# A change to a kernel

A Trainium2 kernel in Tile for eight cores. Each change is traced through the code before it is run; then its result is given, and at the end why.

## The inputs

From the reference program:

~~~python
D_MODEL = 1024
BATCH = 1
SEQ = 1024
DEPTH = 2
N_META = 16
D_MIX = 1024
FOURIER_HEADS = 4
FOURIER_HEAD_DIM = 64
D_FOURIER = FOURIER_HEADS * FOURIER_HEAD_DIM
POOL_WINDOWS = (2, 4, 8, 16)
N_POOL_GROUPS = 4
POOL_GROUP_DIM = 64
D_POOL = N_POOL_GROUPS * POOL_GROUP_DIM
MLA_HEADS = 4
QK_NOPE_DIM = 128
QK_ROPE_DIM = 64
V_HEAD_DIM = 128
D_ATTN = MLA_HEADS * V_HEAD_DIM
Q_LORA_RANK = 384
KV_LORA_RANK = 256
ROPE_THETA = 10000.0
QUERY_BLOCK = 128
NORM_EPS = 1e-6
IN_SIZES = (D_FOURIER, D_FOURIER, D_POOL, D_POOL, Q_LORA_RANK, KV_LORA_RANK, QK_ROPE_DIM, D_ATTN)
D_IN = 2 * D_FOURIER + 2 * D_POOL + Q_LORA_RANK + KV_LORA_RANK + QK_ROPE_DIM + D_ATTN
kernel_name = "hymba_fnet_pool_mla_encoder"
_drawn_inputs = setup_float32
def setup_float32(seed: int = 0) -> dict:
    key = jax.random.key(0)
    ks = jax.random.split(key, 13)
    f32 = jnp.float32
    nrm = lambda k, shape, fan: jax.random.normal(k, shape, f32) * (fan ** -0.5)
    return {
        "x": jax.random.normal(ks[0], (BATCH, SEQ, D_MODEL), f32),
        "meta_tokens": jax.random.normal(ks[1], (N_META, D_MODEL), f32),
        "norm_w": 1.0 + 0.02 * jax.random.normal(ks[2], (DEPTH, D_MODEL), f32),
        "w_in": nrm(ks[3], (DEPTH, D_MODEL, D_IN), D_MODEL),
        "fourier_w": nrm(ks[4], (DEPTH, FOURIER_HEADS, FOURIER_HEAD_DIM, FOURIER_HEAD_DIM), FOURIER_HEAD_DIM),
        "pool_w": nrm(ks[5], (DEPTH, N_POOL_GROUPS, POOL_GROUP_DIM, POOL_GROUP_DIM), POOL_GROUP_DIM),
        "pool_scale": 1.0 + 0.02 * jax.random.normal(ks[6], (DEPTH, D_POOL), f32),
        "q_norm_w": 1.0 + 0.02 * jax.random.normal(ks[7], (DEPTH, Q_LORA_RANK), f32),
        "w_uq": nrm(ks[8], (DEPTH, Q_LORA_RANK, MLA_HEADS * (QK_NOPE_DIM + QK_ROPE_DIM)), Q_LORA_RANK),
        "kv_norm_w": 1.0 + 0.02 * jax.random.normal(ks[9], (DEPTH, KV_LORA_RANK), f32),
        "w_ukv": nrm(ks[10], (DEPTH, KV_LORA_RANK, MLA_HEADS * (QK_NOPE_DIM + V_HEAD_DIM)), KV_LORA_RANK),
        "w_out": nrm(ks[11], (DEPTH, D_MIX, D_MODEL), D_MIX),
        "final_norm_w": 1.0 + 0.02 * jax.random.normal(ks[12], (D_MODEL,), f32),
    }
def setup_float32(seed=0):
    import zlib
    import numpy as np
    out = dict(_drawn_inputs(seed))
    spreads = {}
    factors = {'norm_w': 4.224,
     'pool_scale': 7.785,
     'q_norm_w': 8.0,
     'kv_norm_w': 8.0,
     'final_norm_w': 2.888}
    for name, (base, spread) in spreads.items():
        noise = np.random.default_rng([zlib.crc32(name.encode()), seed]).standard_normal(out[name].shape)
        drawn = base * np.exp(spread * noise) if base else spread * noise
        out[name] = __import__('jax').numpy.asarray(drawn.astype(out[name].dtype))
    for name, factor in factors.items():
        out[name] = (out[name] * factor).astype(out[name].dtype)
    return out
def setup_inputs():
    return {k: jnp.asarray(v).astype(jnp.bfloat16) for k, v in setup_float32(0).items()}
~~~

## The kernel

This version passes the check below.

~~~python
import numpy as np
import concourse.bass as bass
from concourse import mybir
from concourse.libnrt import CoreAddress, get_dma_mask_from_physical, logical_to_physical_core_id
F16 = mybir.dt.float16
F32 = mybir.dt.float32
BF = mybir.dt.bfloat16
AF = mybir.ActivationFunctionType
ALU = mybir.AluOpType
AX = mybir.AxisListType.X
G8 = [list(range(8))]
P = 128
NM = 16
N1 = 144
L = 1040
KD = 8
EPS = 1e-6
SCALE = 192.0 ** -0.5
OUT_S = 8.0
H_S = 1.0 / 16.0
MR = P - NM
GRP = [(0, 1, 2), (3, 4, 5), (6, 7)]
def input_shard_spec():
    return {"x": (None, ("core_a", "core_b", "hbm"), None)}
def _tables():
    pos = np.arange(L)
    tab = np.zeros((8, P, 9, 2, N1), np.float64)
    cs = np.zeros((8, P, N1), np.float64)
    band = np.zeros((8, P, 4, 3, N1), np.float64)
    inv = 1.0 / (10000.0 ** (np.arange(0, 64, 2) / 64.0))
    full = np.zeros((4, L, L))
    for g, w in enumerate((2, 4, 8, 16)):
        for t in range(L):
            lo, hi = max(0, t - w // 2), min(L, t + w // 2)
            full[g, lo:hi, t] += 1.0 / (hi - lo)
            full[g, t, t] -= 1.0
    for c in range(8):
        own = np.concatenate([NM + 128 * c + np.arange(128), np.arange(NM)])
        for r in range(9):
            rows = NM + 128 * r + np.arange(128) if r < 8 else np.arange(NM)
            ang = 2 * np.pi * ((rows[:, None] * own[None]) % L) / L
            lo = 0 if r < 8 else MR
            tab[c, lo:, r, 0] = np.cos(ang) / 32.0
            tab[c, lo:, r, 1] = np.sin(ang) / 32.0
        a = own[None].astype(np.float64) * inv[:, None]
        cs[c, 0:32] = np.cos(a)
        cs[c, 32:64] = np.cos(a)
        cs[c, 64:96] = -np.sin(a)
        cs[c, 96:128] = np.sin(a)
        edge = np.concatenate([NM + 128 * r + np.r_[0:8, 120:128] for r in range(8)])
        for g in range(4):
            sub = full[g][:, own]
            band[c, :, g, 0] = sub[NM + 128 * c: NM + 128 * c + 128]
            e = sub[edge].copy()
            e[16 * c: 16 * c + 16] = 0.0
            e[0:16, 128:] = sub[edge[0:16], 128:]
            band[c, :, g, 1] = e
            band[c, MR:, g, 2] = sub[:NM]
            if c == 0:
                band[c, :, g, 1][0:16, 128:] = 0.0
            else:
                band[c, :, g, 0][:, 128:] = 0.0
    c64 = 2 * np.pi * ((np.arange(64)[:, None] * np.arange(64)[None]) % 64) / 64
    misc = np.zeros((P, 5, P), np.float64)
    misc[:, 0] = np.eye(P)
    for b in range(2):
        misc[64 * b:64 * b + 64, 1, 64 * b:64 * b + 64] = np.cos(c64)
        misc[64 * b:64 * b + 64, 2, 64 * b:64 * b + 64] = np.sin(c64)
    ii = np.arange(P)
    misc[:, 3] = (ii[:, None] % 64) == (ii[None] % 64)
    misc[:, 4] = 1.0
    h = np.float16
    return (tab.reshape(8 * P, 9 * 2 * N1).astype(h), cs.reshape(8 * P, N1).astype(np.float32),
            band.reshape(8 * P, 4 * 3 * N1).astype(h), misc.reshape(P, 5 * P).astype(h))
def kernel(tc, ins, outs):
    nc = tc.nc
    tab_np, cs_np, band_np, misc_np = _tables()
    tab_d = nc.inline_tensor(tab_np, name="dft_tab")
    cs_d = nc.inline_tensor(cs_np, name="rope_tab")
    band_d = nc.inline_tensor(band_np, name="band_tab")
    misc_d = nc.inline_tensor(misc_np, name="misc_tab")
    from contextlib import ExitStack
    with ExitStack() as es:
        es.enter_context(tc.manual_schedule(engines={mybir.EngineType.PE, mybir.EngineType.SP, mybir.EngineType.DVE, mybir.EngineType.Activation}))
        Body(es, tc, ins, outs, tab_d, cs_d, band_d, misc_d).run()
class Body:
    def __init__(self, es, tc, ins, outs, tab_d, cs_d, band_d, misc_d):
        self.tc, self.nc, self.ins, self.outs = tc, tc.nc, ins, outs
        self.tab_d, self.cs_d, self.band_d, self.misc_d = tab_d, cs_d, band_d, misc_d
        self.cp = es.enter_context(tc.sbuf_pool(name="const", bufs=1))
        self.wp = es.enter_context(tc.sbuf_pool(name="work", bufs=1))
        self.ap = es.enter_context(tc.sbuf_pool(name="attn", bufs=2))
        self.pA = es.enter_context(tc.psum_pool(name="pA", bufs=2))
        self.pB = es.enter_context(tc.psum_pool(name="pB", bufs=4))
    def psA(self, shape, dt=F32, name="A"):
        return self.pA.tile(shape, dt, name=name, tag="A")
    def psB(self, shape, dt=F32, name="B"):
        return self.pB.tile(shape, dt, name=name, tag="B")
    def gated(self, gate, dma):
        if gate is not None:
            self.tc.add_manual_dep(
                dma.ins, gate.ins.name,
                mybir.DependencyInfo(mybir.DependencyClass.Sync, mybir.DependencyReason.DATA),
                reason="keep the gather ahead of this load on the DMA queues")
        return dma
    CH = [(1408, 1728), (0, 256), (1024, 1408), (512, 768), (1728, 2240), (256, 512), (768, 1024)]
    def load_chunk(self, l, i, gate=None):
        nc = self.nc
        a, b = self.CH[i]
        wi = self.ins["w_in"][l].rearrange("(k p) c -> p k c", p=P)
        t = self.cp.tile([P, KD, b - a], BF, name=f"w_in{l}_{a}", tag=f"w_in_{a}")
        self.w_in[l][(a, b)] = t
        self.gated(gate, nc.sync.dma_start(out=t[:], in_=wi[:, :, a:b]))
    def w(self, l, a, n=P):
        for (lo, hi), t in self.w_in[l].items():
            if lo <= a and a + n <= hi:
                return t[:, :, a - lo:a - lo + n]
    def load_early(self, l):
        nc, cp, ins = self.nc, self.cp, self.ins
        self.load_chunk(l, 0)
        self.load_chunk(l, 1)
        t = cp.tile([P, 2, 4, 256], BF, name=f"w_ukv{l}")
        self.w_ukv.append(t)
        nc.sync.dma_start(out=t[:], in_=ins["w_ukv"][l].rearrange("(k p) (h c) -> p k h c", p=P, h=4))
        self.load_chunk(l, 2)
        t = cp.tile([P, 3, 4, 192], BF, name=f"w_uq{l}")
        self.w_uq.append(t)
        nc.sync.dma_start(out=t[:], in_=ins["w_uq"][l].rearrange("(k p) (h c) -> p k h c", p=P, h=4))
        self.load_chunk(l, 3)
    def load_late(self, l, gate):
        nc, cp, ins = self.nc, self.cp, self.ins
        pid = self.pid
        for i in (4, 5, 6):
            self.load_chunk(l, i, gate)
        for b in range(2):
            for nm, t in (("fourier_w", self.fw_raw[l]), ("pool_w", self.pw_bd[l])):
                src = ins[nm][l].rearrange("(j b) c d -> b c j d", b=2)
                self.gated(gate, nc.sync.dma_start(out=t[64 * b:64 * b + 64, :, 64 * b:64 * b + 64], in_=src[b]))
        if l == 0:
            self.gated(gate, nc.sync.dma_start(out=self.band[:], in_=self.band_d[bass.ds(pid * P, P), :].rearrange("p (g r c) -> p g r c", g=4, r=3)))
        t = cp.tile([P, KD, 1024], BF, name=f"w_out{l}")
        self.w_out.append(t)
        wo = ins["w_out"][l].rearrange("(k p) c -> p k c", p=P)
        self.gated(gate, nc.sync.dma_start(out=t[:, 0:4], in_=wo[:, 0:4]))
        self.gated(gate, nc.sync.dma_start(out=t[:, 4:8], in_=wo[:, 4:8]))
    def run(self):
        tc, nc, cp, wp, ap, ins = self.tc, self.nc, self.cp, self.wp, self.ap, self.ins
        self.w_in = [{}, {}]
        self.w_ukv, self.w_uq, self.w_out = [], [], []
        self.fw_raw = [cp.tile([P, 2, P], BF, name=f"fw{l}") for l in range(2)]
        self.pw_bd = [cp.tile([P, 2, P], BF, name=f"pw{l}") for l in range(2)]
        x_sb = cp.tile([P, 1024], BF, name="x_sb")
        m_sb = cp.tile([P, 1024], BF, name="m_sb")
        vec = cp.tile([32, P], BF, name="vec")
        self.misc = misc = cp.tile([P, 5, P], F16, name="misc")
        self.cs = cs = cp.tile([P, N1], F32, name="cs")
        self.tab = cp.tile([P, 9, 2 * N1], F16, name="tab")
        self.band = cp.tile([P, 4, 3, N1], F16, name="band")
        ones_bf = self.ones_bf = cp.tile([P, P], BF, name="ones_bf")
        nc.vector.memset(ones_bf[:], 1.0)
        nc.vector.memset(m_sb[:], 0.0)
        eps1 = self.eps1 = cp.tile([P, 1], F32, name="eps1")
        nc.gpsimd.memset(eps1[:], EPS * H_S * H_S)
        eps2 = cp.tile([P, 1], F32, name="eps2")
        nc.gpsimd.memset(eps2[:], EPS / (OUT_S * OUT_S))
        nc.sync.dma_start(out=x_sb[:], in_=ins["x"][0])
        nc.sync.dma_start(out=misc[:], in_=self.misc_d[:, :].rearrange("p (a b) -> p a b", a=5))
        nc.sync.dma_start(out=m_sb[MR:P], in_=ins["meta_tokens"][:, :])
        vecn = cp.tile([16, P], BF, name="vecn")
        nc.scalar.preload_act_table_set("natural_log_exp_and_others")
        nc.scalar.dma_start(out=vecn[:], in_=ins["norm_w"][:, :].rearrange("l (k p) -> (l k) p", p=P))
        nc.scalar.dma_start(out=vec[0:6], in_=ins["q_norm_w"][:, :].rearrange("l (k p) -> (l k) p", p=P))
        nc.scalar.dma_start(out=vec[6:10], in_=ins["kv_norm_w"][:, :].rearrange("l (k p) -> (l k) p", p=P))
        nc.scalar.dma_start(out=vec[10:14], in_=ins["pool_scale"][:, :].rearrange("l (k p) -> (l k) p", p=P))
        pid0 = nc.scalar.partition_id()
        nc.scalar.dma_start(out=cs[:], in_=self.cs_d[bass.ds(pid0 * P, P), :])
        self.load_early(0)
        self.pid = nc.sync.partition_id()
        for l in range(2):
            nc.gpsimd.memset(self.fw_raw[l][:], 0.0)
            nc.gpsimd.memset(self.pw_bd[l][:], 0.0)
        def warm(n):
            wt = self.psA([P, P], name="warm")
            for i in range(n):
                nc.tensor.matmul(wt[:], ones_bf[:], ones_bf[:], start=True, stop=True)
        warm(24)
        ident = self.ident = misc[:, 0, :]
        self.dup64 = misc[:, 3, :]
        identb = self.identb = cp.tile([P, P], BF, name="identb")
        nc.vector.tensor_copy(identb[:], ident)
        self.ident_h = ident_h = cp.tile([P, P], F16, name="ident_h")
        nc.gpsimd.tensor_scalar(ident_h[:], ident, 1.0 / (H_S * OUT_S), None, op0=ALU.mult)
        self.zeros = cp.tile([P, P], F16, name="zeros")
        nc.gpsimd.memset(self.zeros[:], 0.0)
        self.Pr = [cp.tile([P, 9 * P], F16, name=f"Pr{i}") for i in range(3)]
        self.sms = [cp.tile([P, 4], F32, name=f"sm{i}") for i in range(3)]
        for t in self.Pr:
            nc.gpsimd.memset(t[:, 1024:1024 + MR], 0.0)
        self.qmz = cp.tile([P, 4, P], F16, name="qmz")
        nc.gpsimd.memset(self.qmz[:], 0.0)
        self.qrm = cp.tile([P, P], F16, name="qrm")
        nc.gpsimd.memset(self.qrm[:], 0.0)
        pxs = []
        for g, ds in enumerate(GRP):
            px = self.psB([P, len(ds), N1], name="px")
            for j, d in enumerate(ds):
                nc.tensor.matmul(px[:, j, 0:P], x_sb[:, d * P:(d + 1) * P], identb[:], start=True, stop=True)
                nc.tensor.matmul(px[:, j, P:N1], m_sb[:, d * P:(d + 1) * P], identb[:, MR:P], start=True, stop=True)
            pxs.append(px)
        pv = self.psB([P, 32], BF, name="pv")
        nc.tensor.transpose(pv[:, 0:16], vecn[:], identb[0:16, 0:16])
        vcol = cp.tile([P, 32], F32, name="vcol")
        nc.vector.tensor_copy(vcol[:, 0:16], pv[:, 0:16])
        self.qnw = [vcol[:, 16:19], vcol[:, 19:22]]
        self.kvnw = [vcol[:, 22:24], vcol[:, 24:26]]
        self.psc = cp.tile([P, 4], F32, name="psc")
        def vec_rest():
            pv2 = self.psB([P, 16], BF, name="pv2")
            nc.tensor.transpose(pv2[:, 0:14], vec[0:14, :], identb[0:14, 0:14])
            nc.vector.tensor_copy(vcol[:, 16:30], pv2[:, 0:14])
            nc.vector.tensor_scalar(self.psc[:], vcol[:, 26:30], 1.0 / OUT_S, None, op0=ALU.mult)
        self.vec_rest = vec_rest
        nws = cp.tile([P, 8], F32, name="nws")
        nc.vector.tensor_scalar(nws[:], vcol[:, 0:8], H_S, None, op0=ALU.mult)
        self.nw = [nws, vcol[:, 8:16]]
        self.hT, self.xnT, self.sqx = [], [], []
        self.new_stream(0)
        for g, ds in enumerate(GRP):
            for j, d in enumerate(ds):
                if d % 2:
                    nc.scalar.activation(self.xnT[0][:, d, :], pxs[g][:, j, :], AF.Copy, scale=nws[:, d:d + 1])
                else:
                    nc.vector.tensor_scalar(self.xnT[0][:, d, :], pxs[g][:, j, :], nws[:, d:d + 1], None, op0=ALU.mult)
        for g, ds in enumerate(GRP):
            sl = slice(ds[0], ds[-1] + 1)
            nc.vector.tensor_scalar(self.hT[0][:, sl, :], pxs[g][:], H_S, None, op0=ALU.mult)
            nc.scalar.activation(self.sqx[0][:, sl, :], self.hT[0][:, sl, :], AF.Square)
        warm(24)
        self.pxs = pxs
        self.layer(0)
        self.layer(1)
        pf = self.pf
        fs = cp.tile([P, 4], F32, name="fs")
        o_sb = cp.tile([P, 1024], BF, name="o_sb")
        nc.scalar.activation(o_sb[:], pf[:], AF.Square, scale=1.0 / 32.0, accum_out=fs[:, 0:1])
        nc.scalar.activation(fs[:, 1:2], fs[:, 0:1], AF.Ln, bias=eps2[:])
        nc.scalar.activation(fs[:, 2:3], fs[:, 1:2], AF.Exp, scale=-0.5)
        NQT = 4
        qts = [slice(i * 1024 // NQT, (i + 1) * 1024 // NQT) for i in range(NQT)]
        for sl in qts:
            nc.vector.scalar_tensor_tensor(o_sb[:, sl], pf[:, sl], fs[:, 2:3], self.fnw[:, sl], op0=ALU.mult, op1=ALU.mult)
        gO = self.w_out[0]
        with tc.collective(replica_groups=G8, shared_outs=[gO[:]], sems=NQT) as cc:
            for arm in tc.SwitchCoreId(engines=[mybir.EngineType.Pool]):
                rank = arm.logical % 8
                chip = [logical_to_physical_core_id(arm.logical - rank + r, arm.node_id_4) for r in range(8)]
                root = CoreAddress.from_physical(chip[0])
                if rank:
                    for i, sl in enumerate(qts):
                        cc.remote_dma(gO[:, rank, sl], o_sb[:, sl], remote_sem=cc.sems[i], pid=root.pnc, routing_id=root.rid,
                                      dma_engine_mask=get_dma_mask_from_physical(chip[rank], chip[0]))
                else:
                    cc.wait_entry_barrier(synchronizes=[])
                    inc = sum(bin(get_dma_mask_from_physical(c, chip[0])).count("1") for c in chip[1:])
                    for i, sl in enumerate(qts):
                        cc.wait_inc(cc.sems[i], inc, acquire=[gO[:, 1:8, sl]])
        rows = self.outs[0][0].rearrange("(r p) c -> p r c", p=P)
        nc.sync.dma_start(out=rows[:, 0], in_=o_sb[:])
        for sl in qts:
            nc.sync.dma_start(out=rows[:, 1:8, sl], in_=gO[:, 1:8, sl])
    def new_stream(self, l):
        cp = self.cp
        self.hT.append(cp.tile([P, KD, N1], F16, name=f"hT{l}"))
        self.xnT.append(cp.tile([P, KD, N1], F16, name=f"xnT{l}", tag="xnT"))
        self.sqx.append(cp.tile([P, KD, N1], BF, name=f"sqx{l}", tag="sqx"))
    def norm_group(self, l, ps, ds):
        nc = self.nc
        h, x, sq = self.hT[l], self.xnT[l], self.sqx[l]
        sl = slice(ds[0], ds[-1] + 1)
        nc.vector.scalar_tensor_tensor(h[:, sl, :], ps, OUT_S * H_S, self.hT[0][:, sl, :], op0=ALU.mult, op1=ALU.add)
        for d in ds:
            if d % 3 == 2:
                nc.scalar.activation(x[:, d, :], h[:, d, :], AF.Copy, scale=self.nw[l][:, d:d + 1])
            else:
                nc.vector.tensor_scalar(x[:, d, :], h[:, d, :], self.nw[l][:, d:d + 1], None, op0=ALU.mult)
        nc.scalar.activation(sq[:, sl, :], h[:, sl, :], AF.Square)
    def prep_kr(self, l, eng):
        t = self.wp.tile([P, KD, P], BF, name=f"wkr2{l}")
        eng.tensor_copy(t[:, :, 0:64], self.w(l, 1664, 64))
        eng.tensor_copy(t[:, :, 64:96], self.w(l, 1696, 32))
        eng.tensor_copy(t[:, :, 96:128], self.w(l, 1664, 32))
        return t
    def prep_qr(self, l, eng):
        t = self.wp.tile([P, 3, 4, P], BF, name=f"wqr2{l}")
        w = self.w_uq[l]
        eng.tensor_copy(t[:, :, :, 0:64], w[:, :, :, 128:192])
        eng.tensor_copy(t[:, :, :, 64:96], w[:, :, :, 160:192])
        eng.tensor_copy(t[:, :, :, 96:128], w[:, :, :, 128:160])
        return t
    def layer(self, l):
        tc, nc, cp, wp, ap = self.tc, self.nc, self.cp, self.wp, self.ap
        NQ = N1 if l == 0 else P
        X = self.xnT[l]
        w_ukv, w_uq = self.w_ukv[l], self.w_uq[l]
        misc, cs, ident, ones_bf = self.misc, self.cs, self.ident, self.ones_bf
        psA, psB = self.psA, self.psB
        def warm(o, n):
            o = o[:, 0:P] if len(o.shape) == 2 else o[:, 0, 0:P]
            for _ in range(n):
                nc.tensor.matmul(o, ones_bf[:], ones_bf[:], start=True, stop=True)
        def proj(ps, lhs, n):
            for k in range(KD):
                nc.tensor.matmul(ps, lhs[:, k, :], X[:, k, :n], start=(k == 0), stop=(k == KD - 1))
        def rs(dst, src, tname):
            nc.scalar.activation(dst, src, AF.Ln)
            nc.scalar.activation(dst, dst, AF.Exp, scale=-0.5)
        sK = cp.tile([P, 5, P], F16, name=f"sK{l}")
        sV = cp.tile([P, 512], F16, name=f"sV{l}")
        sF = cp.tile([P, 288], F16, name=f"sF{l}")
        gK = cp.tile([P, 8, 640], F16, name=f"gK{l}", tag="gK")
        gV = cp.tile([P, 8, 512], F16, name=f"gV{l}", tag="gV")
        gF = cp.tile([P, 8, 288], F16, name=f"gF{l}", tag="gF")
        kM = wp.tile([P, 5, NM], F16, name="kM")
        mV = wp.tile([P, 512], F16, name="mV")
        wkr2 = self.prep_kr(l, nc.vector) if l == 0 else self.wkr2
        lk = [self.w(l, 1408), self.w(l, 1536), wkr2]
        lq = [self.w(l, 1024 + j * P) for j in range(3)]
        sq = wp.tile([P, 2, N1], BF, name="sq")
        sqq = wp.tile([P, 3, N1], BF, name="sqq")
        uT = wp.tile([P, 4, N1], F16, name="uT")
        R1 = wp.tile([P, N1], F32, name="R1")
        we = wp.tile([P, N1], F32, name="we")
        Tk = wp.tile([P, N1], F32, name="Tk")
        Tq = wp.tile([P, N1], F32, name="Tq")
        csR = wp.tile([P, N1], F32, name="csR")
        ckn = wp.tile([P, 2, N1], F16, name="ckn")
        cqn = wp.tile([P, 3, N1], F16, name="cqn")
        krp = wp.tile([P, N1], F16, name="krp")
        R1b = R1[:, None, :].to_broadcast([P, 2, N1])
        def stat(o, sqt, m, n):
            for k in range(m):
                nc.tensor.matmul(o, ones_bf[:], sqt[:, k, :n], start=(k == 0), stop=(k == m - 1))
        def q_stats(src):
            nc.vector.scalar_tensor_tensor(Tq[:, :NQ], src, 1.0 / 384.0, we[:, :NQ], op0=ALU.mult, op1=ALU.add)
        def q_norm():
            nc.scalar.activation(Tq[:, :NQ], Tq[:, :NQ], AF.Ln)
            nc.scalar.activation(Tq[:, :NQ], Tq[:, :NQ], AF.Exp, scale=-0.5)
            for k in range(3):
                nc.vector.scalar_tensor_tensor(cqn[:, k, :NQ], pq3[:, k, :NQ], self.qnw[l][:, k:k + 1], Tq[:, :NQ], op0=ALU.mult, op1=ALU.mult)
        p0 = psB([P, 3, N1], name="p_kv")
        pfp = psA([P, 2, 512], name="pfp")
        pf_, pp_ = [pfp[:, i, 0:2 * N1].rearrange("p (a n) -> p a n", a=2) for i in range(2)]
        if l == 0:
            for j in range(3):
                proj(p0[:, j, :], lk[j], N1)
                if j == 0:
                    self.vec_rest()
            nc.scalar.activation(sq[:], p0[:, 0:2, :], AF.Square)
            pms = psB([P, 3, N1], name="pms")
            stat(pms[:, 0, :], self.sqx[l], KD, N1)
            stat(pms[:, 1, :], sq, 2, N1)
        else:
            pq3 = psB([P, 3, N1], name="p_q")
            for t in (p0, pq3):
                nc.tensor.matmul(t[:], self.zeros[:], self.hT[0][:, 0:3, :], start=True, stop=False)
            for k in range(KD):
                for j in range(3):
                    nc.tensor.matmul(p0[:, j, :], lk[j][:, k, :], X[:, k, :], start=False, stop=(k == KD - 1 and j == 2))
                for j in range(3):
                    nc.tensor.matmul(pq3[:, j, :NQ], lq[j][:, k, :], X[:, k, :NQ], start=False, stop=(k == KD - 1 and j == 2))
            nc.scalar.activation(sq[:], p0[:, 0:2, :], AF.Square)
            nc.scalar.activation(sqq[:, :, :NQ], pq3[:, :, :NQ], AF.Square)
            pms = psB([P, 3, N1], name="pms")
            stat(pms[:, 0, :], self.sqx[l], KD, N1)
            stat(pms[:, 1, :], sq, 2, N1)
            stat(pms[:, 2, :NQ], sqq, 3, NQ)
        for j in range(2):
            proj(pf_[:, j, :], self.w(l, j * P), N1)
        nc.vector.tensor_scalar(we[:], pms[:, 0, :], EPS / 1024.0, EPS * EPS * H_S * H_S, op0=ALU.mult, op1=ALU.add)
        nc.vector.scalar_tensor_tensor(Tk[:], pms[:, 1, :], 1.0 / 256.0, we[:], op0=ALU.mult, op1=ALU.add)
        nc.scalar.activation(R1[:], pms[:, 0, :], AF.Ln, scale=1.0 / 1024.0, bias=self.eps1[:])
        nc.scalar.activation(Tk[:], Tk[:], AF.Ln)
        nc.scalar.activation(R1[:], R1[:], AF.Exp, scale=-0.5)
        nc.scalar.activation(Tk[:], Tk[:], AF.Exp, scale=-0.5)
        if l:
            q_stats(pms[:, 2, :NQ])
        nc.vector.tensor_tensor(csR[:], cs[:], R1[:], op=ALU.mult)
        nc.vector.tensor_tensor(krp[:], p0[:, 2, :], csR[:], op=ALU.mult)
        for ct in range(2):
            nc.vector.scalar_tensor_tensor(ckn[:, ct, :], p0[:, ct, :], self.kvnw[l][:, ct:ct + 1], Tk[:], op0=ALU.mult, op1=ALU.mult)
        if l:
            for j in range(2):
                proj(pp_[:, j, :], self.w(l, 512 + j * P), N1)
            nc.vector.tensor_tensor(uT[:, 0:2, :], pf_, R1b, op=ALU.mult)
            nc.vector.tensor_tensor(uT[:, 2:4, :], pp_, R1b, op=ALU.mult)
            q_norm()
        pk = [psB([P, 3, N1], name="pk0"), psB([P, 2, N1], name="pk1")]
        nc.tensor.matmul(pk[1][:, 1, :], self.dup64, krp[:], start=True, stop=True)
        for h in range(4):
            o = pk[h // 3][:, h % 3, :]
            for ct in range(2):
                nc.tensor.matmul(o, w_ukv[:, ct, h, 0:128], ckn[:, ct, :], start=(ct == 0), stop=(ct == 1))
        nc.vector.tensor_copy(sK[:, 0:3, :], pk[0][:, :, 0:P])
        gate = nc.scalar.copy(sK[:, 3:5, :], pk[1][:, :, 0:P])
        if l == 0:
            self.gated(gate, nc.sync.dma_start(out=self.tab[:], in_=self.tab_d[bass.ds(self.pid * P, P), :].rearrange("p (r c) -> p r c", r=9)))
        pvv = psA([P, 2, 512], name="pvv")
        for m in range(2):
            for ct in range(2):
                nc.tensor.matmul(pvv[:, m, :], ckn[:, ct, m * NM:m * NM + P], w_ukv[:, ct, :, 128:256], start=(ct == 0), stop=(ct == 1))
        nc.scalar.copy(sV[:], pvv[:, 0, :])
        nc.vector.tensor_copy(kM[:, 0:3, :], pk[0][:, :, P:N1])
        nc.vector.tensor_copy(kM[:, 3:5, :], pk[1][:, :, P:N1])
        nc.scalar.copy(mV[:], pvv[:, 1, :])
        with tc.collective(replica_groups=G8, shared_outs=[gK[:], gV[:], gF[:]], sems=3) as cc:
            incs = [cc.remote_dma_broadcast_einops(gK[:], sK[:].rearrange("p a b -> p (a b)"), remote_sem=cc.sems[0], repeat="R p f -> S p R f")]
            incs.append(cc.remote_dma_broadcast_einops(gV[:], sV[:], remote_sem=cc.sems[1], repeat="R p f -> S p R f"))
            if l == 0:
                pq3 = psB([P, 3, N1], name="p_q")
                for j in range(3):
                    proj(pq3[:, j, :NQ], lq[j], NQ)
                nc.vector.tensor_tensor(uT[:, 0:2, :], pf_, R1b, op=ALU.mult)
                nc.scalar.activation(sqq[:, :, :NQ], pq3[:, :, :NQ], AF.Square)
                for j in range(2):
                    proj(pp_[:, j, :], self.w(l, 512 + j * P), N1)
                nc.vector.tensor_tensor(uT[:, 2:4, :], pp_, R1b, op=ALU.mult)
                psq = psB([P, N1], name="psq")
                stat(psq[:, :NQ], sqq, 3, NQ)
                q_stats(psq[:, :NQ])
                wqr2 = self.prep_qr(l, nc.vector)
                q_norm()
            else:
                wqr2 = self.wqr2
            ptk = psB([P, 2, 2, P], F16, name="ptk")
            for m in range(2):
                for j in range(2):
                    nc.tensor.transpose(ptk[:, m, j, :], uT[:, j, m * NM:m * NM + P], ident)
            fM = wp.tile([P, 256], F16, name="fM")
            nc.scalar.copy(sF[:, 0:256], ptk[:, 0].rearrange("p a b -> p (a b)"))
            nc.vector.tensor_copy(fM[:], ptk[:, 1].rearrange("p a b -> p (a b)"))
            ed = sF[:, 256:288].rearrange("p (a e) -> p a e", a=2)
            nc.gpsimd.tensor_copy(ed[:, :, 0:8], uT[:, 2:4, 0:8])
            nc.gpsimd.tensor_copy(ed[:, :, 8:16], uT[:, 2:4, 120:128])
            incs.append(cc.remote_dma_broadcast_einops(gF[:], sF[:], remote_sem=cc.sems[2], repeat="R p f -> S p R f"))
            cc.wait_inc(cc.sems[0], incs[0], acquire=[gK[:]])
            cc.wait_inc(cc.sems[1], incs[1], acquire=[gV[:]])
            cc.wait_inc(cc.sems[2], incs[2], acquire=[gF[:]])
        qn = wp.tile([P, 4, N1], F16, name="qn")
        qr = wp.tile([P, 4, N1], F16, name="qr")
        for hp in range(2):
            pq = psB([P, 2, N1], name="pq")
            pr = psB([P, 2, N1], name="pr")
            for hh in range(2):
                h = hp * 2 + hh
                for k in range(3):
                    nc.tensor.matmul(pq[:, hh, :NQ], w_uq[:, k, h, 0:128], cqn[:, k, :NQ], start=(k == 0), stop=(k == 2))
            for hh in range(2):
                h = hp * 2 + hh
                for k in range(3):
                    nc.tensor.matmul(pr[:, hh, :NQ], wqr2[:, k, h, :], cqn[:, k, :NQ], start=(k == 0), stop=(k == 2))
            nc.scalar.copy(qn[:, hp * 2:hp * 2 + 2, :NQ], pq[:, :, :NQ])
            nc.vector.tensor_tensor(qr[:, hp * 2:hp * 2 + 2, :NQ], pr[:, :, :NQ], cs[:, None, :NQ].to_broadcast([P, 2, NQ]), op=ALU.mult)
        if l == 0:
            qmz, qrm = self.qmz, self.qrm
            for h in range(4):
                nc.gpsimd.tensor_copy(qmz[:, h, 32 * h:32 * h + NM], qn[:, h, P:N1])
            nc.gpsimd.tensor_copy(qrm[:].rearrange("p (h n) -> p h n", h=4)[:, :, 0:NM], qr[:, :, P:N1])
        ptok = wp.tile([P, 3, 256], F16, name="ptok")
        pp2 = psB([P, 2, 2, P], F16, name="pp2")
        for m in range(2):
            for j in range(2):
                nc.tensor.transpose(pp2[:, m, j, :], uT[:, 2 + j, m * NM:m * NM + P], ident)
        gate = nc.vector.tensor_copy(ptok[:, 0:2, :], pp2[:].rearrange("p m a b -> p m (a b)"))
        if l == 0:
            self.load_late(0, gate)
            self.load_early(1)
        w_out = self.w_out[l]
        gT = cp.tile([P, 8, N1], F16, name=f"gT{l}", tag="gT")
        mix = cp.tile([P, 8, N1], F16, name=f"mix{l}", tag="mix")
        gcols = [1728, 1856, 1984, 2112, 256, 384, 768, 896]
        late, gdone = [], []
        def flush():
            if l == 0 and not gdone:
                return
            while late:
                late.pop(0)()
        def gates(grp):
            flush()
            pg = psB([P, 3, N1], name="pg")
            n = len(grp)
            for j, gi in enumerate(grp):
                proj(pg[:, j, :NQ], self.w(l, gcols[gi]), NQ)
            sl = slice(grp[0], grp[-1] + 1)
            graw = ap.tile([P, 3, N1], F16, name="graw")
            gcl = ap.tile([P, 3, N1], F16, name="gcl")
            ge = ap.tile([P, 3, N1], F32, name="ge")
            nc.vector.tensor_tensor(graw[:, :n, :NQ], pg[:, :n, :NQ], R1[:, None, :NQ].to_broadcast([P, n, NQ]), op=ALU.mult)
            nc.vector.tensor_scalar(gcl[:, :n, :NQ], graw[:, :n, :NQ], -43.0, None, op0=ALU.max)
            nc.scalar.activation(ge[:, :n, :NQ], gcl[:, :n, :NQ], AF.Exp, scale=-1.0)
            nc.scalar.activation(ge[:, :n, :NQ], ge[:, :n, :NQ], AF.Ln, bias=1.0)
            nc.scalar.activation(gcl[:, :n, :NQ], ge[:, :n, :NQ], AF.Exp, scale=-1.0)
            gdone.append(grp)
            late.insert(0, lambda: nc.vector.tensor_tensor(gT[:, sl, :NQ], gcl[:, :n, :NQ], graw[:, :n, :NQ], op=ALU.mult))
        Zs = wp.tile([P, 2, 2, N1], F16, name="Zs")
        def fourier(ct):
            pz = psB([P, 2, N1], name="pz")
            for r in range(9):
                lhs = gF[:, r, ct * P:(ct + 1) * P] if r < 8 else fM[:, ct * P:(ct + 1) * P]
                rhs = self.tab[:, r, :].rearrange("p (a n) -> p a n", a=2)[:, :, :NQ]
                nc.tensor.matmul(pz[:, :, :NQ], lhs, rhs, start=(r == 0), stop=(r == 8))
            nc.vector.tensor_copy(Zs[:, ct, :, :NQ], pz[:, :, :NQ])
        fAB = wp.tile([P, 2, 2, P], F16, name="fAB")
        pls = wp.tile([P, 2, N1], F16, name="pls")
        def pool1():
            edc = wp.tile([P, 2, 8, 16], F16, name="edc")
            nc.gpsimd.tensor_copy(edc[:], gF[:, :, 256:288].rearrange("p r (a e) -> p a r e", a=2))
            ped = psB([P, 256], F16, name="ped")
            for j in range(2):
                nc.tensor.transpose(ped[:, j * P:(j + 1) * P], edc[:, j].rearrange("p r e -> p (r e)"), ident)
            nc.vector.tensor_copy(ptok[:, 2, :], ped[:])
            nrm = 32.0 / np.sqrt(L * 64.0) / OUT_S
            pab = psB([P, 2, 2, P], name="pab")
            for j in range(2):
                nc.tensor.matmul(pab[:, 0, j, :], misc[:, 1, :], self.fw_raw[l][:, j, :], start=True, stop=True)
                nc.tensor.matmul(pab[:, 1, j, :], misc[:, 2, :], self.fw_raw[l][:, j, :], start=True, stop=True)
            nc.scalar.activation(fAB[:, 0], pab[:, 0], AF.Copy, scale=float(nrm))
            nc.scalar.activation(fAB[:, 1], pab[:, 1], AF.Copy, scale=float(-nrm))
            for j in range(2):
                pp = psB([P, 2, N1], name="pp")
                for b in range(2):
                    g = 2 * j + b
                    for i, blk in enumerate((0, 2, 1)):
                        nc.tensor.matmul(pp[:, b, :NQ], ptok[:, i, j * P:(j + 1) * P], self.band[:, g, blk, :NQ], start=(i == 0), stop=(i == 2))
                nc.scalar.copy(pls[0:64, j, :NQ], pp[0:64, 0, :NQ])
                nc.scalar.copy(pls[64:128, j, :NQ], pp[64:128, 1, :NQ])
        def mixfp():
            flush()
            py = psB([P, 2, N1], name="py")
            for ct in range(2):
                nc.tensor.matmul(py[:, ct, :NQ], fAB[:, 0, ct, :], Zs[:, ct, 0, :NQ], start=True, stop=False)
                nc.tensor.matmul(py[:, ct, :NQ], fAB[:, 1, ct, :], Zs[:, ct, 1, :NQ], start=False, stop=True)
            pyp = psB([P, 2, N1], name="pyp")
            for j in range(2):
                nc.tensor.matmul(pyp[:, j, :NQ], self.pw_bd[l][:, j, :], pls[:, j, :NQ], start=True, stop=True)
            nc.vector.tensor_tensor(mix[:, 0:2, :NQ], py[:, :, :NQ], gT[:, 4:6, :NQ], op=ALU.mult)
            for j in range(2):
                nc.vector.scalar_tensor_tensor(mix[:, 2 + j, :NQ], pyp[:, j, :NQ], self.psc[:, 2 * l + j:2 * l + j + 1], gT[:, 6 + j, :NQ], op0=ALU.mult, op1=ALU.mult)
        Ga, Gb, Gc = [lambda g=g: gates(g) for g in ((0, 1, 2), (3, 4, 5), (6, 7))]
        Z0, Z1 = [lambda c=c: fourier(c) for c in range(2)]
        if l == 0:
            plan = [[], [], [], [Z0], [Ga, Gb], [Z1], [Gc, pool1], [mixfp]]
        else:
            plan = [[Ga], [Gb], [Gc], [Z0], [Z1], [pool1], [mixfp]]
        def fill():
            for f in plan.pop(0):
                f()
        tiles = [0, 1, 4, 2, 3] if l == 0 else [0, 1, 2, 3]
        nt = len(tiles)
        def qside(h):
            if h < 4:
                return [(qn[:, h, 0:P], h), (qr[:, h, 0:P], 4)]
            return [(self.qmz[:, hh, :], hh) for hh in range(4)] + [(self.qrm[:], 4)]
        fill()
        psm = psB([P, 5, NM], name="psm")
        for h in tiles:
            q = qside(h)
            for c, (a, kk) in enumerate(q):
                nc.tensor.matmul(psm[:, h, :], a, kM[:, kk, :], start=(c == 0), stop=(c == len(q) - 1))
        Sm = wp.tile([P, 5, NM], F32, name="Sm")
        nc.vector.tensor_copy(Sm[:, 0:nt, :], psm[:, 0:nt, :])
        mM = wp.tile([P, 5], F32, name="mM")
        nc.vector.reduce_max(mM[:, 0:nt], Sm[:, 0:nt, :], axis=AX)
        PTs, sms = {}, {}
        def score(i):
            h = tiles[i]
            q = qside(h)
            S = psA([P, 1024], name="S")
            for half in range(2):
                for c, (a, kk) in enumerate(q):
                    nc.tensor.matmul(S[:, half * 512:(half + 1) * 512], a, gK[:, half * 4:half * 4 + 4, kk * P:(kk + 1) * P], start=(c == 0), stop=(c == len(q) - 1))
            mx = ap.tile([P, 4], F32, name="mx")
            nc.vector.reduce_max(mx[:, 0:1], S[:], axis=AX)
            nc.vector.tensor_scalar(mx[:, 3:4], mx[:, 0:1], mM[:, h:h + 1], -SCALE, op0=ALU.max, op1=ALU.mult)
            Pr = self.Pr[i % 3]
            sm = self.sms[i % 3]
            nc.scalar.activation(Pr[:, 0:1024], S[:], AF.Exp, bias=mx[:, 3:4], scale=SCALE, accum_out=sm[:, 1:2])
            nc.scalar.activation(Pr[:, 1024 + MR:], Sm[:, h, :], AF.Exp, bias=mx[:, 3:4], scale=SCALE, accum_out=sm[:, 0:1])
            sms[i] = sm
        def norm(i):
            sm, Pr = sms[i], self.Pr[i % 3]
            nc.vector.tensor_tensor(sm[:, 2:3], sm[:, 0:1], sm[:, 1:2], op=ALU.add)
            nc.vector.reciprocal(sm[:, 3:4], sm[:, 2:3])
            nc.vector.tensor_scalar(Pr[:], Pr[:], sm[:, 3:4], None, op0=ALU.mult)
        def transp(i, nwarm=0):
            Pr = self.Pr[i % 3]
            PT = PTs[i] = ap.tile([P, 9, P], F16, name="PT")
            pa = psB([P, 4, P], F16, name="pTa")
            pb = psB([P, 5, P], F16, name="pTb")
            for _ in range(nwarm):
                nc.tensor.transpose(pa[:, 0, :], ident, ident)
            for r in range(9):
                o = pa[:, r, :] if r < 4 else pb[:, r - 4, :]
                nc.tensor.transpose(o, Pr[:, r * P:(r + 1) * P], ident)
            nc.vector.tensor_copy(PT[:, 0:4, :], pa[:])
            nc.scalar.copy(PT[:, 4:9, :], pb[:])
        pos = {}
        def pv_mm(i):
            h, PT = tiles[i], PTs[i]
            def vv(r, hh):
                return gV[:, r, hh * P:(hh + 1) * P] if r < 8 else mV[:, hh * P:(hh + 1) * P]
            if h < 4:
                po = pos[i] = psB([P, P], name="po")
                for r in range(9):
                    nc.tensor.matmul(po[:], vv(r, h), PT[:, r, :], start=(r == 0), stop=(r == 8))
            else:
                po = pos[i] = psB([P, 4, NM], name="pom")
                for hh in range(4):
                    for r in range(9):
                        nc.tensor.matmul(po[:, hh, :], vv(r, hh), PT[:, r, 32 * hh:32 * hh + NM], start=(r == 0), stop=(r == 8))
        def pv_evac(i):
            h, po = tiles[i], pos[i]
            if l == 0 and i < 2:
                nc.scalar.activation(mix[:, 4 + h, 0:P], po[:], AF.Copy, scale=1.0 / OUT_S)
                late.append(lambda: nc.vector.tensor_tensor(mix[:, 4 + h, 0:P], mix[:, 4 + h, 0:P], gT[:, h, 0:P], op=ALU.mult))
                return
            if h < 4:
                nc.vector.scalar_tensor_tensor(mix[:, 4 + h, 0:P], po[:], 1.0 / OUT_S, gT[:, h, 0:P], op0=ALU.mult, op1=ALU.mult)
            else:
                nc.vector.scalar_tensor_tensor(mix[:, 4:8, P:N1], po[:], 1.0 / OUT_S, gT[:, 0:4, P:N1], op0=ALU.mult, op1=ALU.mult)
        if l == 0:
            def outproj(ks, last):
                if ks[0] == 0:
                    self.pho = psA([P, 2, 512], name="pho")
                    self.pho2 = psB([P, 2, N1], name="pho2")
                for g, ds in enumerate(GRP):
                    o = self.pho[:, g, 0:3 * N1].rearrange("p (a n) -> p a n", a=3) if g < 2 else self.pho2[:]
                    if ks[0] == 0:
                        nc.tensor.matmul(o, self.zeros[:], X[:, 0:len(ds), :], start=True, stop=False)
                    for j, d in enumerate(ds):
                        for k in ks:
                            nc.tensor.matmul(o[:, j, :], w_out[:, k, d * P:(d + 1) * P], mix[:, k, :], start=False, stop=(last and k == ks[-1] and j == len(ds) - 1))
                if last:
                    for g, ds in enumerate(GRP):
                        o = self.pho[:, g, 0:3 * N1].rearrange("p (a n) -> p a n", a=3) if g < 2 else self.pho2[:]
                        self.norm_group(1, o, ds)
        else:
            def outproj(ks, last):
                if ks[0] == 0:
                    self.pf = psA([P, 1024], name="pfin")
                pf = self.pf
                for half in range(2):
                    sl = slice(half * 512, half * 512 + 512)
                    for k in ks:
                        nc.tensor.matmul(pf[:, sl], mix[:, k, 0:P], w_out[:, k, sl], start=(k == 0), stop=(last and k == ks[-1]))
                    if ks[0] == 0:
                        for dd in range(4):
                            d = half * 4 + dd
                            nc.tensor.matmul(pf[:, d * P:(d + 1) * P], self.hT[1][:, d, 0:P], self.ident_h[:], start=False, stop=False)
        score(0)
        fill()
        score(1)
        fill()
        norm(0)
        for i in range(nt - 1):
            transp(i, 40 if l == 0 and i == 0 else 0)
            norm(i + 1)
            if i + 2 < nt:
                score(i + 2)
            pv_mm(i)
            fill()
            flush()
            pv_evac(i)
        transp(nt - 1)
        fill()
        flush()
        if l == 0:
            self.wkr2 = self.prep_kr(1, nc.gpsimd)
            self.wqr2 = self.prep_qr(1, nc.gpsimd)
            self.load_late(1, None)
            self.fnw = cp.tile([P, 1024], BF, name="fnw")
            nc.sync.dma_start(out=self.fnw[:], in_=self.ins["final_norm_w"][:].rearrange("(o d) -> o d", o=1).to_broadcast([P, 1024]))
            self.new_stream(1)
        outproj([0, 1, 2, 3], False)
        pv_mm(nt - 1)
        pv_evac(nt - 1)
        outproj([4, 5, 6], False)
        outproj([7], True)
~~~

## The check

Each version is built for the chip and then run in the instruction-level simulator with its race detector on. The run must end, and the outputs must be finite and agree with the reference within bounds. A version can fail by a data race, a semaphore race, a deadlock, NaN or inf, wrong values, a read of memory that it has not written, or a refusal by the build. The simulator fills memory that was never written with NaN and refuses most reads of bytes that still belong to an earlier tile. Tile gives a tile its slot at its first write; tiles of one tag take their slots in the order in which the code first writes them, while other ready work may be reordered; a deadlock over slots is found when the kernel is built.

## Change 1, to the kernel above

~~~diff
--- before.py
+++ after.py
@@ -478,29 +478,31 @@
         gT = cp.tile([P, 8, N1], F16, name=f"gT{l}", tag="gT")
         mix = cp.tile([P, 8, N1], F16, name=f"mix{l}", tag="mix")
         gcols = [1728, 1856, 1984, 2112, 256, 384, 768, 896]
-        late, gdone = [], []
+        late, lateA, lateM = [], [], []
+        def flushA(n=9):
+            while lateA and n:
+                lateA.pop(0)()
+                n -= 1
         def flush():
-            if l == 0 and not gdone:
-                return
             while late:
                 late.pop(0)()
         def gates(grp):
-            flush()
             pg = psB([P, 3, N1], name="pg")
             n = len(grp)
             for j, gi in enumerate(grp):
                 proj(pg[:, j, :NQ], self.w(l, gcols[gi]), NQ)
             sl = slice(grp[0], grp[-1] + 1)
-            graw = ap.tile([P, 3, N1], F16, name="graw")
-            gcl = ap.tile([P, 3, N1], F16, name="gcl")
+            graw = wp.tile([P, 3, N1], F16, name="graw{}".format(grp[0]))
+            gcl = wp.tile([P, 3, N1], F16, name="gcl{}".format(grp[0]))
             ge = ap.tile([P, 3, N1], F32, name="ge")
             nc.vector.tensor_tensor(graw[:, :n, :NQ], pg[:, :n, :NQ], R1[:, None, :NQ].to_broadcast([P, n, NQ]), op=ALU.mult)
             nc.vector.tensor_scalar(gcl[:, :n, :NQ], graw[:, :n, :NQ], -43.0, None, op0=ALU.max)
-            nc.scalar.activation(ge[:, :n, :NQ], gcl[:, :n, :NQ], AF.Exp, scale=-1.0)
-            nc.scalar.activation(ge[:, :n, :NQ], ge[:, :n, :NQ], AF.Ln, bias=1.0)
-            nc.scalar.activation(gcl[:, :n, :NQ], ge[:, :n, :NQ], AF.Exp, scale=-1.0)
-            gdone.append(grp)
-            late.insert(0, lambda: nc.vector.tensor_tensor(gT[:, sl, :NQ], gcl[:, :n, :NQ], graw[:, :n, :NQ], op=ALU.mult))
+            def acts():
+                nc.scalar.activation(ge[:, :n, :NQ], gcl[:, :n, :NQ], AF.Exp, scale=-1.0)
+                nc.scalar.activation(ge[:, :n, :NQ], ge[:, :n, :NQ], AF.Ln, bias=1.0)
+                nc.scalar.activation(gcl[:, :n, :NQ], ge[:, :n, :NQ], AF.Exp, scale=-1.0)
+                late.insert(0, lambda: nc.vector.tensor_tensor(gT[:, sl, :NQ], gcl[:, :n, :NQ], graw[:, :n, :NQ], op=ALU.mult))
+            lateA.append(acts)
         Zs = wp.tile([P, 2, 2, N1], F16, name="Zs")
         def fourier(ct):
             pz = psB([P, 2, N1], name="pz")
@@ -534,7 +536,6 @@
                 nc.scalar.copy(pls[0:64, j, :NQ], pp[0:64, 0, :NQ])
                 nc.scalar.copy(pls[64:128, j, :NQ], pp[64:128, 1, :NQ])
         def mixfp():
-            flush()
             py = psB([P, 2, N1], name="py")
             for ct in range(2):
                 nc.tensor.matmul(py[:, ct, :NQ], fAB[:, 0, ct, :], Zs[:, ct, 0, :NQ], start=True, stop=False)
@@ -548,9 +549,9 @@
         Ga, Gb, Gc = [lambda g=g: gates(g) for g in ((0, 1, 2), (3, 4, 5), (6, 7))]
         Z0, Z1 = [lambda c=c: fourier(c) for c in range(2)]
         if l == 0:
-            plan = [[], [], [], [Z0], [Ga, Gb], [Z1], [Gc, pool1], [mixfp]]
+            plan = [[], [], [Z0], [Ga, Gb], [Z1], [Gc, pool1]]
         else:
-            plan = [[Ga], [Gb], [Gc], [Z0], [Z1], [pool1], [mixfp]]
+            plan = [[Ga], [Gb, Gc], [Z0], [Z1], [pool1]]
         def fill():
             for f in plan.pop(0):
                 f()
@@ -561,6 +562,7 @@
                 return [(qn[:, h, 0:P], h), (qr[:, h, 0:P], 4)]
             return [(self.qmz[:, hh, :], hh) for hh in range(4)] + [(self.qrm[:], 4)]
         fill()
+        flushA()
         psm = psB([P, 5, NM], name="psm")
         for h in tiles:
             q = qside(h)
@@ -571,16 +573,22 @@
         mM = wp.tile([P, 5], F32, name="mM")
         nc.vector.reduce_max(mM[:, 0:nt], Sm[:, 0:nt, :], axis=AX)
         PTs, sms = {}, {}
-        def score(i):
+        Ss = {}
+        def score_mm(i):
             h = tiles[i]
             q = qside(h)
-            S = psA([P, 1024], name="S")
+            S = Ss[i] = psA([P, 1024], name="S")
             for half in range(2):
                 for c, (a, kk) in enumerate(q):
                     nc.tensor.matmul(S[:, half * 512:(half + 1) * 512], a, gK[:, half * 4:half * 4 + 4, kk * P:(kk + 1) * P], start=(c == 0), stop=(c == len(q) - 1))
-            mx = ap.tile([P, 4], F32, name="mx")
+        mxs = {}
+        def score_max(i):
+            h, S = tiles[i], Ss[i]
+            mx = mxs[i] = ap.tile([P, 4], F32, name="mx")
             nc.vector.reduce_max(mx[:, 0:1], S[:], axis=AX)
             nc.vector.tensor_scalar(mx[:, 3:4], mx[:, 0:1], mM[:, h:h + 1], -SCALE, op0=ALU.max, op1=ALU.mult)
+        def score_exp(i):
+            h, S, mx = tiles[i], Ss[i], mxs[i]
             Pr = self.Pr[i % 3]
             sm = self.sms[i % 3]
             nc.scalar.activation(Pr[:, 0:1024], S[:], AF.Exp, bias=mx[:, 3:4], scale=SCALE, accum_out=sm[:, 1:2])
@@ -601,8 +609,12 @@
             for r in range(9):
                 o = pa[:, r, :] if r < 4 else pb[:, r - 4, :]
                 nc.tensor.transpose(o, Pr[:, r * P:(r + 1) * P], ident)
+            if i + 2 < nt:
+                score_max(i + 2)
             nc.vector.tensor_copy(PT[:, 0:4, :], pa[:])
             nc.scalar.copy(PT[:, 4:9, :], pb[:])
+            if i + 2 < nt:
+                score_exp(i + 2)
         pos = {}
         def pv_mm(i):
             h, PT = tiles[i], PTs[i]
@@ -621,7 +633,7 @@
             h, po = tiles[i], pos[i]
             if l == 0 and i < 2:
                 nc.scalar.activation(mix[:, 4 + h, 0:P], po[:], AF.Copy, scale=1.0 / OUT_S)
-                late.append(lambda: nc.vector.tensor_tensor(mix[:, 4 + h, 0:P], mix[:, 4 + h, 0:P], gT[:, h, 0:P], op=ALU.mult))
+                lateM.append(lambda: nc.vector.tensor_tensor(mix[:, 4 + h, 0:P], mix[:, 4 + h, 0:P], gT[:, h, 0:P], op=ALU.mult))
                 return
             if h < 4:
                 nc.vector.scalar_tensor_tensor(mix[:, 4 + h, 0:P], po[:], 1.0 / OUT_S, gT[:, h, 0:P], op0=ALU.mult, op1=ALU.mult)
@@ -656,23 +668,28 @@
                         for dd in range(4):
                             d = half * 4 + dd
                             nc.tensor.matmul(pf[:, d * P:(d + 1) * P], self.hT[1][:, d, 0:P], self.ident_h[:], start=False, stop=False)
-        score(0)
-        fill()
-        score(1)
+        for i in range(2):
+            score_mm(i)
+            score_max(i)
+            score_exp(i)
         fill()
         norm(0)
         for i in range(nt - 1):
+            if i + 2 < nt:
+                score_mm(i + 2)
             transp(i, 40 if l == 0 and i == 0 else 0)
             norm(i + 1)
-            if i + 2 < nt:
-                score(i + 2)
+            flushA(9 if l == 0 else 1)
+            fill()
             pv_mm(i)
-            fill()
             flush()
             pv_evac(i)
+            while i >= 2 and lateM:
+                lateM.pop(0)()
         transp(nt - 1)
-        fill()
+        flushA()
         flush()
+        mixfp()
         if l == 0:
             self.wkr2 = self.prep_kr(1, nc.gpsimd)
             self.wqr2 = self.prep_qr(1, nc.gpsimd)
~~~

### Trace

1. Hunks in order.
- `lateA`, `lateM` and `flushA(n=9)` are new. `flush()` loses its `gdone` guard, and `gates` loses its opening flush.
- `graw` and `gcl` move from `ap` (2 buffers, one tag each) to `wp` (1 buffer) under `graw0/3/6` and `gcl0/3/6`.
- The three gate activations go into `acts()`, queued on `lateA`.
- `mixfp` loses its flush and leaves both plans for a direct call.
- `score` splits into `score_mm`, `score_max` and `score_exp`, with `Ss` and `mxs`.
- `transp(i)` now emits the max and exp of i+2. Early `mix` products go to `lateM`.
- The driver loop is reordered.

2. Names. Does any removed name survive? `gdone` was read only in `flush` and `gates`, and both reads are gone. All calls to `score(` are replaced. `Ss[i]` is set in `score_mm`, `mxs[i]` in `score_max` and `sms[i]` in `score_exp`. `norm(i + 1)` needs `sms[i+1]`: at i=0 it comes from the opening loop, and at i=1 from `transp(0)`, which emitted `score_exp(2)`. At l=0, `transp(2)` emits 4 and i=3 skips because 5 < 5 is false. Every name is set before it is read.

3. Plan lengths. Layer 0 has nt=5, with fills before `psm`, after the opening scores, and in trips 0 to 3, which is 6. The list `[[], [], [Z0], [Ga, Gb], [Z1], [Gc, pool1]]` has 6. Layer 1 has nt=4, so 2 + 3 = 5, against 5 entries. No pop meets an empty list and no job is left over.

4. Does every `gT` slice exist before its reader at l=0?
- i=0: `flushA` finds nothing, Z0 runs, and `pv_evac(0)` copies without the gate and queues one product on `lateM`.
- i=1: `flushA(9)` comes before `fill`, so it is empty. Ga and Gb then queue two acts, `flush` has nothing, and evac 1 queues a second product.
- i=2: `flushA(9)` runs both acts and `late` becomes [B, A]. After Z1 and `pv_mm(2)`, `flush` writes `gT[3:6]` and `gT[0:3]`. `pv_evac(2)` is tile 4 and reads `gT[:, 0:4, P:N1]`, already written. Then `while i >= 2 and lateM` multiplies mix 4 and 5.
- i=3: Gc queues its acts; evac reads `gT[:, 2]`, written at i=2.
- Tail: `flushA()` and `flush()` write `gT[6:8]` before `mixfp()` reads 4:8. The last evac reads `gT[:, 3]`.

All eight mix rows are written before the `outproj` call that reads them.

5. The same at l=1. The first fill runs Ga, and `flushA()` emits its acts, so `late` is [A]. The second fill queues Gb and Gc. At i=0 `flushA(1)` pops B and `flush` runs B then A before evac 0 reads `gT[:, 0]`. At i=1 C is emitted and flushed. Evacs 1, 2 and 3 and `mixfp` therefore find their slices. `lateM` is never filled, because its append requires `l == 0`.

6. Could a deferred lambda bind the wrong gate group? `sl`, `n`, `graw`, `gcl` and `ge` are locals of one `gates` call, so each `acts` keeps its own. The `lateM` lambda takes `h` from its own `pv_evac` call. Binding is right.

7. Does deferral clobber the gate buffers? With one shared pair of buffers, three pending groups would be a problem at l=1. The names `"graw{}".format(grp[0])` and `"gcl{}"` separate them. Layer 1 reuses each slot after layer 0's last flush, earlier in the code. `ge` has two slots and is first written in `acts`, in the order A, B, C. C needs A's slot, and A's last reader is the third activation of A's own acts, already emitted. No cycle arises.

8. Space. Old `graw` and `gcl`: 2 tags × 2 × 864 = 3456 bytes per partition. New: 6 × 864 = 5184, a growth of 1728. Summing the printed tiles gives roughly 159.5 kB for const, 26.6 kB for work and 11.6 kB for attn, near 197.7 kB before the change and 199.4 kB after. The Trainium skill's SBUF page gives about 208 KiB usable, or 212992 bytes. It fits with more than 13 kB spare.

9. Two-bank `pA` slots, two of them. `score_mm(2)` at i=0 precedes `transp(0)` and needs S0's slot; S0's readers, max 0 and exp 0, were emitted in the opening loop. `score_mm(3)` needs S1, likewise emitted. `score_mm(4)` at i=2 needs S2, whose exp is in `transp(0)`. `pho` needs S3, whose exp is in `transp(1)`. At l=1, `pfin` needs S2, also finished in `transp(0)`. Each release precedes the write that waits for it.

10. `pB`, four slots, l=0. The order is psm, pTa0, pTb0, pz, po0, pTa1, pTb1, pgA, pgB, po1, pTa2, pTb2, pz1, po2, pTa3, pTb3, pgC, ped, pab, pp, pp, po3, pTa4, pTb4, py, pyp, pho2, po4. Could a fourth predecessor's reader be emitted too late?
- pTa1 waits on psm, copied to `Sm`.
- pgA waits on pTb0, copied in `transp(0)`.
- pgB waits on pz, copied to `Zs`.
- po1 waits on po0, read by evac 0.
- ped waits on po2, whose evac follows the flush at i=2.
- the second pp waits on pgC, which `graw` reads inside `gates`, not in the deferred part.
- po3 waits on ped, copied to `ptok`.
- pyp waits on po3, read by evac 3.

All lie behind the waiting write in code order.

11. `pB`, l=1: pgA, psm, pgB, pgC, pTa0, pTb0, pz, po0, then pTa1, pTb1, pz1, po1, pTa2, pTb2, ped, pab, pp, pp, po2, pTa3, pTb3, py, pyp, po3. po0 waits on pgC, read by its `graw` instruction at once. pab waits on po1, evacuated at i=1. po2 waits on ped. Again every edge points backward, so the program-ordered queues cannot form a loop.

12. Is `score_max(i+2)` ahead of the PT copy on the Vector queue a hazard? It waits for S(i+2), whose matmuls precede the transposes on PE. The transposes wait only on `norm(i)`, emitted earlier. `score_exp(i+2)` writes `Pr[(i+2) % 3]`, last read by `transp(i-1)`; at i=1 that is Pr[0], read in `transp(0)`. It differs from Pr[1], in use, and Pr[2], which `norm(2)` is about to scale. `sms` rotates the same way. `mx` has two slots; mx2 needs exp 0, emitted. Tile's tracking orders these reuses.

13. PSUM banks: max and exp of one S are chained through `mx[:, 3:4]`, so the Vector and Scalar reads do not overlap. The deferred activations touch SBUF only. The PSUM page warns about two engines in one bank × quadrant; separate live tiles occupy separate banks, and Tile serialises accesses within one.

14. Moved `fill` and weight reloads: `load_late(1, None)` still comes after Gc, the last layer 0 reader of columns 256:512, 768:1024 and 1728:2240. The final layer 0 reads of `gF` and `gV` still precede the layer 1 collective. Operands and dtypes are unchanged.

15. Weighing: no step leaves a fault. The riskiest new access is `mixfp` reading `gT[:, 6:8]` without its own flush; `flushA()` followed by `flush()` just above the call closes it. The forecast is that the version passes.

Verdict before the run: it passes the check (chance of passing: 94 in 100).

### Result

The version passed the check.

## Why change 1 passed

A near version read memory that it had not written, or went out of bounds:

~~~text
concourse.bass_interp.WorkerFailure: Worker process crashed during simulation: 1 (exit code 1), 2 (exit code 1), 3 (exit code 1), 4 (exit code 1), 6 (exit code 1), 7 (exit code 1), 8 (exit code 1)
Worker 1 raised RuntimeError: Attempt to read data for sbuf tensor gT0_534 (id: 79) accessed memory that's uninitialized
(The other workers' errors are in this exception's `raised`, and on stderr.)
~~~

From that version to this one:

~~~diff
--- before.py
+++ after.py
@@ -479,8 +479,9 @@
         mix = cp.tile([P, 8, N1], F16, name=f"mix{l}", tag="mix")
         gcols = [1728, 1856, 1984, 2112, 256, 384, 768, 896]
-        late, lateA = [], []
-        def flushA():
-            while lateA:
+        late, lateA, lateM = [], [], []
+        def flushA(n=9):
+            while lateA and n:
                 lateA.pop(0)()
+                n -= 1
         def flush():
             while late:
@@ -633,5 +634,5 @@
             if l == 0 and i < 2:
                 nc.scalar.activation(mix[:, 4 + h, 0:P], po[:], AF.Copy, scale=1.0 / OUT_S)
-                late.append(lambda: nc.vector.tensor_tensor(mix[:, 4 + h, 0:P], mix[:, 4 + h, 0:P], gT[:, h, 0:P], op=ALU.mult))
+                lateM.append(lambda: nc.vector.tensor_tensor(mix[:, 4 + h, 0:P], mix[:, 4 + h, 0:P], gT[:, h, 0:P], op=ALU.mult))
                 return
             if h < 4:
@@ -679,9 +680,11 @@
             transp(i, 40 if l == 0 and i == 0 else 0)
             norm(i + 1)
-            flushA()
+            flushA(9 if l == 0 else 1)
             fill()
             pv_mm(i)
             flush()
             pv_evac(i)
+            while i >= 2 and lateM:
+                lateM.pop(0)()
         transp(nt - 1)
         flushA()
~~~

The weakest place is layer 0's early mix products. `pv_evac` for trips 0 and 1 copies `po` ungated and postpones the multiply by `gT[:, h, 0:P]`, while Ga and Gb are issued only in trip 1 and their `acts` run only at trip 2's `flushA`.

The near version put that multiply on `late`. In trip 0 evac appends it. In trip 1 `flushA()` finds nothing, `fill()` merely queues the two `acts`, and `flush()` then issues the multiply for tile 0 although nothing has yet written `gT`. The message, an uninitialised read of `gT0_534`, fits; it names the tensor and not the instruction, but in code order this multiply is the only read of layer 0's `gT` issued ahead of the write of its slice.

This version appends to `lateM`, drained only under `while i >= 2 and lateM`. At trip 2 `flushA(9)` runs both `acts`, `flush()` writes `gT[3:6]` and `gT[0:3]`, and only then do the two multiplies run. `flushA(9 if l == 0 else 1)` changes nothing in layer 0, where at most two entries are pending.

The original kernel was protected by `if l == 0 and not gdone: return` and by `late.insert(0, ...)`, which put gate writes ahead of the products. The deciding rule, that a read must be emitted after its producer, is read from the code and confirmed by the message.

On a chip. No chip run of this version is shown, and a pass in the simulator leaves that open.

The trace in hindsight. The forecast was right. Step 4 decided it by running trips 0 to 3 with all three queues, `late`, `lateA` and `lateM`, although step 15 named `gT[:, 6:8]` in `mixfp` as the riskiest read.

Step 10 is false in four pairs. By its own list the fourth predecessor of pTa1 is pTa0 ("pTa1 waits on psm"), of pgA pz ("pgA waits on pTb0"), of pgB po0 ("pgB waits on pz") and of po1 pTa1 ("po1 waits on po0"). The readers of the right ones are still emitted earlier.

Step 12's "The transposes wait only on `norm(i)`" is false: `pa` and `pb` also need `pB` slots. Step 14 holds only for its three column ranges taken together: by `gcols`, Gc reads 768:1024, and Gb is the last reader of the other two.

The pass settles the doubts over space and slots.

To carry over. When a deferred producer is moved later, as the gate activations are here, run each deferral queue trip by trip and check that every postponed consumer is drained after its producer's write is emitted.
